# A change to a kernel

A Trainium2 kernel in raw Bass. Each change is traced through the code before it is run; then its result is given, and at the end why.

## The inputs

From the reference program:

~~~python
D_MODEL = 1024
BATCH = 1
SEQ = 256
DEPTH = 2
RET_HEADS = 8
RET_DK = 64
RET_DV = D_MODEL // RET_HEADS
RET_CHUNK = 128
RET_ROPE_BASE = 10000.0
ATT_HD = 64
ATT_HEADS = D_MODEL // ATT_HD
ATT_KV_HEADS = 4
WINDOW = 128
ATT_BLOCK = 128
ROPE_DIMS = ATT_HD // 4
ROPE_THETA = 500000.0
PEER_HEADS = 8
PEER_NKEYS = 128
PEER_EXPERTS = PEER_NKEYS * PEER_NKEYS
PEER_QDIM = 256
PEER_TOPK = 16
PEER_CHUNK = 128
EPS = 1e-6
NEG_INF = -1e30
kernel_name = "hybrid_retention_swa_peer_adaln"
_drawn_inputs = setup_inputs
def setup_inputs(seed: int = 0) -> dict:
    key = jax.random.key(seed)
    ks = jax.random.split(key, 18)
    D = D_MODEL
    in_w = 2 * RET_HEADS * RET_DK + 2 * RET_HEADS * RET_DV + ATT_HEADS * ATT_HD + 2 * ATT_KV_HEADS * ATT_HD + 2 * D
    nrm = jax.random.normal
    x = nrm(ks[0], (BATCH, SEQ, D), jnp.float32)
    c = nrm(ks[1], (BATCH, D), jnp.float32)
    positions = (jnp.arange(SEQ, dtype=jnp.int32)[None, :]
                 + jax.random.randint(ks[2], (BATCH, 1), 0, 1024, dtype=jnp.int32))
    ada_w = nrm(ks[3], (DEPTH, D, 6 * D), jnp.float32) * (0.2 * D ** -0.5)
    ada_b = nrm(ks[4], (DEPTH, 6 * D), jnp.float32) * 0.1
    norm1_g = 1.0 + 0.05 * nrm(ks[5], (DEPTH, D), jnp.float32)
    norm2_g = 1.0 + 0.05 * nrm(ks[6], (DEPTH, D), jnp.float32)
    w_in = nrm(ks[7], (DEPTH, D, in_w), jnp.float32) * D ** -0.5
    ret_gn_g = 1.0 + 0.05 * nrm(ks[8], (DEPTH, RET_HEADS * RET_DV), jnp.float32)
    sinks = 0.5 * nrm(ks[9], (DEPTH, ATT_HEADS), jnp.float32)
    w_out = nrm(ks[10], (DEPTH, D, D), jnp.float32) * D ** -0.5
    peer_wq = nrm(ks[11], (DEPTH, D, PEER_HEADS * PEER_QDIM), jnp.float32) * D ** -0.5
    peer_k1 = nrm(ks[12], (DEPTH, PEER_HEADS, PEER_NKEYS, PEER_QDIM // 2), jnp.float32) * (PEER_QDIM // 2) ** -0.5
    peer_k2 = nrm(ks[13], (DEPTH, PEER_HEADS, PEER_NKEYS, PEER_QDIM // 2), jnp.float32) * (PEER_QDIM // 2) ** -0.5
    peer_u = nrm(ks[14], (DEPTH, PEER_EXPERTS, D), jnp.float32) * D ** -0.5
    peer_v = nrm(ks[15], (DEPTH, PEER_EXPERTS, D), jnp.float32) * PEER_HEADS ** -0.5
    final_g = 1.0 + 0.05 * nrm(ks[16], (D,), jnp.float32)
    return {"x": x, "c": c, "positions": positions, "ada_w": ada_w, "ada_b": ada_b,
            "norm1_g": norm1_g, "norm2_g": norm2_g, "w_in": w_in, "ret_gn_g": ret_gn_g,
            "sinks": sinks, "w_out": w_out, "peer_wq": peer_wq, "peer_k1": peer_k1,
            "peer_k2": peer_k2, "peer_u": peer_u, "peer_v": peer_v, "final_g": final_g}
def setup_inputs(seed=0):
    import zlib
    import numpy as np
    out = dict(_drawn_inputs(seed))
    spreads = {}
    factors = {'norm1_g': 5.647, 'norm2_g': 5.557, 'ret_gn_g': 8.0, 'sinks': 32.762}
    for name, (base, spread) in spreads.items():
        noise = np.random.default_rng([zlib.crc32(name.encode()), seed]).standard_normal(out[name].shape)
        drawn = base * np.exp(spread * noise) if base else spread * noise
        out[name] = __import__('jax').numpy.asarray(drawn.astype(out[name].dtype))
    for name, factor in factors.items():
        out[name] = (out[name] * factor).astype(out[name].dtype)
    return out
~~~

## The kernel

This version passes the check below. Parts that the changes do not touch are left out, as marked.

~~~python
from contextlib import ExitStack
import concourse.bass as bass
import concourse.mybir as mybir
import numpy as np
F32 = mybir.dt.float32
F32R = mybir.dt.float32r
F16 = mybir.dt.float16
I32 = mybir.dt.int32
U32 = mybir.dt.uint32
U16 = mybir.dt.uint16
ALU = mybir.AluOpType
ACT = mybir.ActivationFunctionType
AX_X = mybir.AxisListType.X
ds = bass.ds
P = 128
D = 1024
SEQ = 256
DEPTH = 2
EPS = 1e-6
KC = D // P
# ... lines 21 to 26 left out
PH, NKEYS, TOPK = 8, 128, 16
# ... lines 28 to 36 left out
N_WOUT, N_WQ, N_U, N_V = KC, 2 * PH, NKEYS, NKEYS
B_WIN = 0
B_WOUT = B_WIN + N_WIN
B_WQ = B_WOUT + N_WOUT
B_U = B_WQ + N_WQ
B_V = B_U + N_U
N_TOKEN = C_AQ - C_RV + C_GB - C_AV
E_WIN = N_WIN - N_TOKEN
E_WQ, E_U, E_ALL = E_WIN, E_WIN + N_WQ, E_WIN + N_WQ + N_U
N_BLOCKS = B_V + N_V
LIFTED = {base + s for base in (B_WQ, N_BLOCKS, N_BLOCKS + B_WQ) for s in range(2)}
# ... lines 48 to 63 left out
ANGLE_AT = 13
PE_GROUP = 3
MOD_WIN = tuple(len(at) for at in MOD_AT)
MOD_V_AT = ((86, 92, 98, 104, 110, 116) + tuple(N_U + m for m in (4, 10, 60, 119, 120, 124)), ())
MOD_L = (MOD_FIRST, MOD_FIRST + MOD_WIN[0] + len(MOD_V_AT[0]))
assert MOD_L[1] + MOD_WIN[1] + len(MOD_V_AT[1]) == DEPTH * N_MOD
assert MOD_L[1] == N_MOD + 2 * KC and not MOD_WIN[0] % 2
# ... lines 71 to 77 stand in the diff
N_GATE = DENSE // BATCH
N_PICK = PH * TOPK
SP_GROUPS = P // N_SPARSE
SP_STEPS = -(-N_PICK // SP_GROUPS)
SP_PICKS = SP_GROUPS * SP_STEPS
SP_ROWS = SP_GROUPS * N_SPARSE
TAIL = slice(P // 2, P)
# ... lines 85 to 87 left out
TOK_AT = 7
# ... lines 89 to 113 left out
W_HFULL = NKEYS * DENSE
W_ROWS = W_HFULL + KC * DENSE
assert W_ROWS + 2 * D + 2 * SP_PICKS <= W_SCORE and SP_PICKS == N_PICK and SP_ROWS == P
UNIT_BLOCKS = 5
Q_FIRST = 7
N_EARLY = N_WQ - Q_FIRST
N_U1 = UNIT_BLOCKS * UNITS - N_EARLY
TURN_AT = N_U1 + 2
G_FIRST = N_U1 + 5
N_HALF = UNIT_BLOCKS * PH - N_EARLY
TOK_COPY_AT = N_HALF - 3
SPREAD_AT = N_HALF + 5
M_PROD = N_U1 + 6
N_PROD = N_U - M_PROD
FIRST_U = range(TOK_AT - 1, N_HALF)
# ... lines 129 to 135 stand in the diff
    return l > 0 and (4 <= m < C_RV or C_AQ <= m < C_AV or C_GB <= m < GA_RAW)
def evicted(m):
    if m >= B_WQ:
        return E_WQ + m - B_WQ
    return m - (C_AQ - C_RV) * (m >= C_AQ) - (C_GB - C_AV) * (m >= C_GB)
def covered(n):
    count = 1
    while isinstance(n, int) and n - count in RAW:
# ... lines 144 to 153 left out
def dot_at(j):
    if j < EARLY_DOTS:
        return SPREAD_AT + (N_U1 - SPREAD_AT) * j // EARLY_DOTS
    return TURN_AT + 1 + (N_U - 4 - TURN_AT) * (j - EARLY_DOTS) // (SP_STEPS - EARLY_DOTS)
# ... lines 158 to 169 left out
V_SINK = V_ADAB + DEPTH * N_MOD
V_C = V_SINK + DEPTH * AH
# ... lines 172 to 188 left out
    def wait(self, value=None):
# ... lines 190 to 200 left out
def build(nc, x, c, positions, consts, decay, mask, vectors, ada, win, wout, wq, keys, u, v, u_rows, out):
    ctx = ExitStack()
    with ctx:
# ... lines 204 to 209 left out
        h_both = sb("h_both", [P, 2, KC, SEQ], F32R)
        h_hi, h_lo = h_both[:, 0], h_both[:, 1]
        raw = sb("raw", [P, RING, D])
        w_hi = sb("w_hi", [P, 2, D], F32R)
        w_lo = sb("w_lo", [P, 2, D], F32R)
        p_both = sb("p_both", [P, 2, 2, SEQ], F32R)
# ... lines 216 to 229 left out
        acted = sb("acted", [P, 2, SEQ])
# ... lines 231 to 237 left out
        ps = ctx.enter_context(nc.psum_tensor("ps", [P, 8, 512], F32))
        trig_dram = nc.dram_tensor("trig_scratch", [P, 4 * SEQ], F32, kind="Internal").ap()
        ident, ones, iota = (con[:, a:a + P] for a in (K_ID, K_ONE, K_IOTA))
        ident_r = p_hi[:, 0, 0:P]
# ... lines 242 to 277 left out
        acts = words(0, NKEYS, DENSE)
        mixed = words(W_HFULL, D)
        h_tok = words(W_SCORE + 2 * D, D)
        h_full = words(W_HFULL, KC, DENSE)
# ... lines 282 to 296 left out
        hi_ready, lo_ready, block_done, out_taken = map(sem, ("hi_ready", "lo_ready", "block_done", "out_taken"))
# ... lines 298 to 330 left out
        ones_ready, score_used, producted = map(sem, ("ones_ready", "score_used", "producted"))
        phi_ready, plo_ready = map(sem, ("phi_ready", "plo_ready"))
        y_done, y_low, ulow_copied, sq_paired = map(sem, ("y_done", "y_low", "ulow_copied", "sq_paired"))
# ... lines 334 to 341 left out
        EV = E_ALL
        bank = lambda b: ps[:, b, :]
        E, M, Y = (0, 1), (2, 3), (4, 5, 6, 7)
        YC = (1, 0, 2, 3, 4, 5, 6, 7)
        def sq_wait(eng, q, k):
            if 0 < q < 2 * DEPTH and k >= 4:
                eng.wait_ge(sq_own, 4 * (q - 1) + k - 3)
            else:
# ... lines 350 to 355 stand in the diff
            def load(src, i, j, base, l):
                n = base + RING * i + j
                if isinstance(n, int) and n - RING in RAW:
                    sp.wait_ge(block_done, n - RING + 1)
                else:
                    ge(sp, lo_ready, n - RING + 1)
                sp.dma_start(raw[:, j, :], src(l, RING * i + j)).then_inc(raw_in[j], 16)
# ... lines 363 to 369 left out
            def swap(l, g):
                c, half = (2 * g, RDK // 2) if g < 4 else (C_AQ + 2 * (g - 4), AHD // 8)
                ge(sp, rotated, N_ROT * l + g - 1)
                sp.wait_ge(out_taken, l * EV + evicted(c + 1) + 1)
# ... lines 374 to 407 left out
            srcs = [(N_WIN, lambda l, m: win[l, m]), (N_WOUT, lambda l, m: wout[l, m]),
                    (N_WQ, lambda l, m: wq[l, m]), (N_U, lambda l, m: u[l, m]), (N_V, lambda l, m: v[l, m])]
            for l in range(DEPTH):
                base = l * N_BLOCKS
                for q, (count, src) in enumerate(srcs):
# ... lines 413 to 417 left out
                    if q == 0:
                        if l:
                            for j in range(RING):
                                load(src, 0, j, base, l)
                            sp.wait_ge(block_done, l * N_BLOCKS)
# ... lines 423 to 530 left out
        def _(act):
            st = Steps(act, act_step)
            def round_hi(n, j):
                act.wait_ge(raw_in[j], (n - j) * (16 // RING) + 16)
                ge(act, block_done, n - 3 if isinstance(n, int) and n - 2 in RAW else n - 1)
                nc.scalar.copy(w_hi[:, j % 2, :], raw[:, j, :]).then_inc(hi_ready, covered(n))
            def take(n, dst, func, m):
                act.wait_ge(block_done, n + 1)
                nc.scalar.activation(dst, bank(home(m))[:, 0:SEQ], func).then_inc(out_taken, 1)
# ... lines 540 to 562 left out
            def take_pair(q, dst):
                act.wait_ge(pair_scaled, q)
                for s in range(2):
                    nc.scalar.activation(dst[:, s, :], dst[:, s, :], ACT.Identity, bias=lift_shift[:, s:s + 1]
                                         ).then_inc(out_taken, 1)
# ... lines 568 to 600 left out
            def take_eight(n, dst):
                act.wait_ge(block_done, n + KC)
                for a in range(KC // 2):
                    nc.scalar.copy(dst[:, 2 * a:2 * a + 2, :], bank(4 + a).rearrange("p (a t) -> p a t", a=2)).then_inc(out_taken, 2)
            for l in range(DEPTH):
                norm(2 * l, SH1, l * N_BLOCKS)
                def copy_v(f):
                    act.wait_ge(block_done, l * N_BLOCKS + C_RV + 4 * (f + 1))
                    for t in range(TB):
                        nc.scalar.copy(vtok[:, t, V_HALF * f:V_HALF * (f + 1)], bank((M, E)[f][t])).then_inc(v_copied, 1)
                def copy_av():
                    act.wait_ge(block_done, l * N_BLOCKS + C_GB)
                    nc.scalar.copy(vtok[:, :, D:VW], bank(M[1]).rearrange("p (t n) -> p t n", t=TB)).then_inc(v_copied, 1)
# ... lines 614 to 653 left out
                def copy_p(b, g):
# ... lines 655 to 661 left out
                    nc.scalar.copy(o, i_).then_inc(att_copied, 1)
                def merged_hi(g):
                    act.wait_ge(merged, 4 * l + g + 1)
                    o = h_hi[:, 2 * g:2 * g + 2, :] if g else p_hi[:]
                    nc.scalar.copy(o, hf[:, 2 * g:2 * g + 2, :]).then_inc(mhi_ready, 1)
                for m in range(N_WIN):
# ... lines 668 to 675 left out
                    if wide(l, m):
                        act.wait_ge(block_done, n + 1)
                        nc.scalar.copy(pj[:, m:m + 1, :], bank(home(m))[:, SEQ:2 * SEQ]).then_inc(wide_copied, 1)
                    elif not (C_RV <= m < C_AQ or C_AV <= m < C_GB):
                        if wide(l, m - 1):
                            act.wait_ge(out_taken, l * EV + evicted(m))
# ... lines 682 to 711 left out
                    if m in (41, 42):
                        gb = pj[:, C_GB + 4 * (m - 41):C_GB + 4 * (m - 40), :]
                        act.wait_ge(out_taken, l * EV + evicted(GA_RAW))
# ... lines 715 to 720 left out
                act.wait_ge(block_done, l * N_BLOCKS + N_WIN)
                for g in (1, 2):
                    merged_hi(g)
                for k in range(N_WOUT - 1):
                    if k < N_WOUT - 2:
                        round_hi(l * N_BLOCKS + B_WOUT + k + 2, (k + 2) % RING)
                    else:
                        round_hi(l * N_BLOCKS + B_WQ + 2, 2)
# ... lines 729 to 732 left out
                norm(2 * l + 1, SH2, l * N_BLOCKS + B_WQ)
                def copy_scores(pair):
                    for g in (2 * pair, 2 * pair + 1):
                        act.wait_ge(score_ready, 8 * l + g + 1)
                        unit = PH * (g % 2) + 2 * pair
                        nc.scalar.copy(score[:, unit:unit + 2, :],
                                       bank(M[g % 2]).rearrange("p (a n) -> p a n", a=2)).then_inc(score_copied, 1)
                for m in range(N_WQ):
                    n = l * N_BLOCKS + B_WQ + m
# ... lines 742 to 744 left out
                    if m >= N_WQ - KC:
                        k = m - (N_WQ - KC)
                        act.wait_ge(h_ready, KC * (2 * l + 2))
                        nc.scalar.activation(h_full[:, k, :], hf[:, k, 0:DENSE], ACT.Identity,
# ... lines 749 to 751 left out
                def fill(g):
                    lo, hi = M_PROD + 4 * g, min(M_PROD + 4 * g + 4, N_U)
                    nc.scalar.copy(acts[:, lo:hi, :].rearrange("p m (h t) -> p (m h) t", h=2),
                                   ones[:, 0:DENSE // 2].unsqueeze(1).broadcast_to([P, 2 * (hi - lo), DENSE // 2])
                                   ).then_inc(ones_ready, 1)
                def hot(b):
                    if b >= 2:
                        act.wait_ge(gate_mat, N_GATE * l + b - 1)
                    for t in range(ACT_TOK):
                        o = hot2[:, b % 2, POOL_TOK + t, :]
                        col = b * BATCH + POOL_TOK + t
# ... lines 763 to 765 left out
                    for t in range(ACT_TOK):
                        o = hot2[:, b % 2, POOL_TOK + t, :]
                        col = b * BATCH + POOL_TOK + t
# ... lines 769 to 771 left out
                def round_pair(m, s):
                    nc.scalar.copy(pair_hi[s][:, 0:2, 0:nd], acts[:, ds(m, 2), 0:nd]).then_inc(phi_ready, 1)
                nd = DENSE
                n_fill = (N_PROD + 3) // 4
                nc.scalar.activation(small[:, 0, 3, 0:1], eps, ACT.Gelu)
                for m in range(N_U):
                    n = l * N_BLOCKS + B_U + m
                    for b in range(N_GATE):
                        if gate_after(b) - 1 == m:
                            if b == 0:
                                act.wait_ge(choices_ready, 2 * (l + 1))
                            hot(b)
                    if m == N_U - 1:
                        act.wait_ge(gate_used, N_GATE * (l + 1))
                        round_pair(V_PLAIN, 1)
# ... lines 787 to 804 stand in the diff
                        half = m - TOK_COPY_AT
                        if half == 0:
                            act.wait_ge(tok_turned, l + 1)
                            act.wait_ge(score_used, l + 1)
                        nc.scalar.copy(h_own[TAIL, 512 * half:512 * (half + 1)], bank(M[half])[TAIL]).then_inc(tok_copied, 1)
                    if 8 <= m < 8 + 4 * n_fill and m % 4 == 0:
                        fill((m - 8) // 4)
# ... lines 812 to 814 left out
                def outputs(i, end=False):
                    for j in range(RING):
                        m = RING * i + j
                        n = l * N_BLOCKS + B_V + m
                        if j % 2 == 0 and not (end and j) and not (isinstance(m, int) and m < V_PLAIN):
                            act.wait_ge(block_done, n)
# ... lines 821 to 823 left out
                        if end and j == 2 and l < DEPTH - 1:
                            round_hi(n + 4, 2)
                act.wait_ge(producted, (l + 1) * N_PROD)
                act.wait_ge(row_used, 2 * SP_STEPS * l + SP_STEPS)
                nc.scalar.activation(dots, dots, ACT.Gelu).then_inc(sp_gelu, 1)
# ... lines 829 to 832 left out
            squares(2 * DEPTH)
            root(2 * DEPTH)
        @block.vector
        def _(dve):
# ... lines 837 to 839 left out
            def low(n, j):
                dve.wait_ge(hi_ready, n + 1)
                tt(w_lo[:, j % 2, :], raw[:, j, :], w_hi[:, j % 2, :].bitcast(F32), ALU.subtract).then_inc(lo_ready, covered(n))
# ... lines 843 to 921 left out
            def scale_pair(q, n):
                dve.wait_ge(block_done, n + 2)
# ... lines 924 to 951 left out
            for l in range(DEPTH):
# ... lines 953 to 1016 left out
                def merge(g):
# ... lines 1018 to 1020 left out
                    dve.wait_ge(out_taken, l * EV + evicted(C_RG + 2 * g + 1) + 1)
# ... lines 1022 to 1037 left out
                def add_wide(m):
                    at = [j for j in range(N_WIN) if wide(l, j)].index(m)
                    dve.wait_ge(wide_copied, at + 1)
                    tt(pj[:, m, :], pj[:, m, :], bank(home(m))[:, 0:SEQ], ALU.add).then_inc(out_taken, 1)
# ... lines 1042 to 1089 left out
                for k in range(KC):
                    if k < KC - 2:
                        dve.wait_ge(mix_done, 3 * l + k // 2 + 1)
                    else:
                        dve.wait_ge(block_done, l * N_BLOCKS + B_WQ)
# ... lines 1095 to 1159 left out
                nd = DENSE
                nc.vector.tensor_copy(ident_r, ident).then_inc(ident_ready, 1)
# ... lines 1162 to 1183 left out
                def weigh(b, products):
                    if b == 0:
                        dve.wait_ge(ones_ready, (l + 1) * ((N_PROD + 3) // 4))
                        dve.wait_ge(out_taken, l * EV + E_U + M_PROD)
# ... lines 1188 to 1190 left out
                    if products:
                        dve.wait_ge(producted, l * N_PROD + products)
# ... lines 1193 to 1195 left out
                def product(m, weighed):
                    dve.wait_ge(out_taken, l * EV + E_U + m + 1)
                    if weighed:
                        dve.wait_ge(gate_used, N_GATE * l + weighed)
                    tt(acts[:, m, 0:nd], acts[:, m, 0:nd], acted[:, m % 2, 0:nd], ALU.mult).then_inc(producted, 1)
                def low_pair(m):
                    s = m // 2 % 2
                    dve.wait_ge(phi_ready, l * V_PAIRS + m // 2)
                    tt(pair_lo[s][:, 0:2, 0:nd], acts[:, m:m + 2, 0:nd], pair_hi[s][:, 0:2, 0:nd].bitcast(F32), ALU.subtract
# ... lines 1205 to 1236 left out
                def mod_beside(at):
                    if at in MOD_V_AT[l]:
                        k = MOD_V_AT[l].index(at)
                        dve.wait_ge(mod_in2[k % 2], 16 * (len(MOD_V_AT[0]) // 2 * l + k // 2 + 1))
                        mod_block(MOD_L[l] + MOD_WIN[l] + k, mod_ring2[:, k % 2, :])
                weighed = products = 0
                for m in range(N_U):
                    if n0 + m + 1 not in RAW:
                        low(n0 + m + 1, (n0 + m + 1) % RING)
                    mod_beside(m)
                    if m == N_HALF:
# ... lines 1248 to 1250 left out
                    if m == N_HALF - 4:
# ... lines 1252 to 1264 left out
                    if m == TURN_AT + 1:
                        dve.wait_ge(choice_turned, l + 1)
                        turned_gate = bank(M[1])[:, 0:SEQ]
                        us.done(nc.vector.tensor_copy(row16[:], bank(M[0])[:, SEQ:2 * SEQ]))
                        nc.vector.tensor_copy(rt[:, 1, :], bank(M[0])[:, 0:SEQ]).then_inc(choices_ready, 1)
                        us.link(ts(gate16[:, 1, :], turned_gate, GATE_SCALE, None, ALU.mult))
# ... lines 1271 to 1279 stand in the diff
                            weighed += 1
                        if gate_after(b) - 1 == m:
                            hot(b)
                    for j in range(SP_STEPS):
                        if dot_at(j) == m:
                            dot(j)
                assert weighed == N_GATE
                low_pair(V_PLAIN)
                product(N_U - 1, weighed)
                dve.wait_ge(producted, (l + 1) * N_PROD)
                n0 = l * N_BLOCKS + B_V
                def add_low(p):
                    dve.wait_ge(block_done, n0 + N_V - N_NARROW + p)
                    for k in (2 * p - 2, 2 * p - 1):
                        stt(xT[:, k, :], bank(YC[k])[:, nd:nd + SEQ], mod[:, l, G2 + k:G2 + k + 1], xT[:, k, :],
                            ALU.mult, ALU.add).then_inc(y_low, 1)
                def outputs(i, end=False):
                    for j in range(RING):
# ... lines 1298 to 1302 left out
                        if not (end and j == RING - 1) and n0 + RING * i + j + 1 not in RAW:
                            low(n0 + RING * i + j + 1, (j + 1) % RING)
                        if j % 2 == 0 and not (end and j) and RING * i + j >= V_PLAIN:
                            low_pair(RING * i + j + 2)
                        mod_beside(N_U + RING * i + j)
# ... lines 1308 to 1315 left out
                if l + 1 < DEPTH:
# ... lines 1317 to 1321 left out
                for k in range(KC):
                    if k < KC - 1:
                        dve.wait_ge(y_done, (KC - 1) * l + k + 1)
                    else:
                        dve.wait_ge(block_done, (l + 1) * N_BLOCKS)
                    to = xT[:, k, 0:nd]
                    stt(to, bank(YC[k])[:, 0:nd], mod[:, l, G2 + k:G2 + k + 1], to, ALU.mult, ALU.add).then_inc(x_ready, 1)
            rstd_chain(2 * DEPTH)
# ... lines 1330 to 1332 left out
        def _(pe):
            mm, turn = nc.tensor.matmul, nc.tensor.transpose
            def project(n, e, j, both=False, nd=SEQ, behind=2, to=None, then=None):
                s = j % 2
                pe.wait_ge(hi_ready, n + 1)
                if e is not None:
                    ge(pe, out_taken, e - behind + 1)
                full = bank(E[s] if to is None else to)
                o = full[:, 0:nd]
                for k in range(KC):
                    w = w_hi[:, s, P * k:P * (k + 1)]
                    if both:
                        mm(full.rearrange("p (a t) -> p a t", a=2), w, h_both[:, :, k, :], start=(k == 0), stop=False,
                           skip_group_check=True)
                    else:
                        mm(o, w, h_hi[:, k, 0:nd], start=(k == 0), stop=False)
                        mm(o, w, h_lo[:, k, 0:nd], start=False, stop=False)
                pe.wait_ge(lo_ready, n + 1)
                for k in range(KC):
                    last = mm(o, w_lo[:, s, P * k:P * (k + 1)], h_hi[:, k, 0:nd], start=False, stop=(k == KC - 1),
                              skip_group_check=both)
                if then:
                    last = then()
                last.then_inc(block_done, 1)
# ... lines 1357 to 1365 left out
            def project_eight():
                for k in range(KC):
                    s = k % 2
                    def part(m, w, h):
                        return mm(bank(4 + m // 2)[:, SEQ * (m % 2):SEQ * (m % 2 + 1)], w[:, s, P * m:P * (m + 1)], h[:, k, :],
                                  start=(k == 0 and m % 2 == 0 and w is w_hi and h is h_hi),
                                  stop=(k == KC - 1 and w is w_lo), skip_group_check=True)
                    pe.wait_ge(hi_ready, k + 1)
                    pe.wait_ge(hhi_ready, k + 1)
                    for m in range(KC):
                        part(m, w_hi, h_hi)
                    pe.wait_ge(h_ready, k + 1)
                    for m in range(KC):
                        part(m, w_hi, h_lo)
                    pe.wait_ge(lo_ready, k + 1)
                    for m in range(KC):
                        last = part(m, w_lo, h_hi)
                    last.then_inc(block_done, 1)
            def lifted_pair(q, n):
# ... lines 1385 to 1389 left out
                for k in range(KC):
                    pe.wait_ge(lift_ready, KC * (q - 1) + k + 1)
                    for s in range(2):
                        last = mm(bank(M[s])[:, 0:LW], raw[:, s, P * k:P * (k + 1)], lifted[:, k, :], start=(k == 0),
                                  stop=(k == KC - 1))
                        if k == KC - 1:
                            last.then_inc(block_done, 1)
                    if k == SUMS_AT:
                        square_sums(q)
            def project_pair(q, n, e):
                o = [bank(E[s])[:, 0:SEQ] for s in range(2)]
                def with_hi(s, k):
                    mm(o[s], w_hi[:, s, P * k:P * (k + 1)], h_hi[:, k, :], start=(k == 0), stop=False)
                def with_lo(s, k):
                    return mm(o[s], w_hi[:, s, P * k:P * (k + 1)], h_lo[:, k, :], start=False, stop=(k == KC - 1))
                def low_with_hi(s, k):
                    mm(o[s], w_lo[:, s, P * k:P * (k + 1)], h_hi[:, k, :], start=False, stop=False)
                pe.wait_ge(hi_ready, n + 2)
                ge(pe, out_taken, e)
                pe.wait_ge(lo_ready, n + 1)
# ... lines 1410 to 1419 left out
                with_lo(0, KC - 1).then_inc(block_done, 1)
                pe.wait_ge(lo_ready, n + 2)
                for k in range(KC):
                    low_with_hi(1, k)
                with_lo(1, KC - 1).then_inc(block_done, 1)
            def add_half(j):
                return mm(bank(EU[j % 4])[:, 0:DENSE], ident_r, p_both[:, 1, j % 2, 0:DENSE], start=False, stop=True,
                          skip_group_check=True)
            def project_wide(l, m, j, after_wide=True):
                s, n = j % 2, l * N_BLOCKS + B_U + m
                pe.wait_ge(hi_ready, n + 1)
                pe.wait_ge(out_taken, l * EV + E_U + m - 2)
                o = bank(EU[j % 4])
                for k in range(KC):
                    mm(o[:, 0:2 * DENSE].rearrange("p (a t) -> p a t", a=2), w_hi[:, s, P * k:P * (k + 1)], h_both[:, :, k, 0:DENSE],
                       start=(k == 0), stop=False, skip_group_check=True)
                pe.wait_ge(lo_ready, n + 1)
                for k in range(KC):
# ... lines 1438 to 1444 stand in the diff
                n = l * N_BLOCKS + B_U + m
                j = n % RING
# ... lines 1447 to 1453 stand in the diff
                last.then_inc(block_done, 1)
            def stage_wide(l):
                with pe.Fori(0, (N_HALF - TOK_AT) // LONG) as i:
                    for j in range(LONG):
                        project_wide(l, TOK_AT + LONG * i + j, TOK_AT + j)
            def square_sum(q, k):
                sq_wait(pe, q, k)
                last = mm(bank(E[1])[:, 0:SEQ], ones, sq[:, k, :], start=(k == 0), stop=(k == KC - 1))
# ... lines 1462 to 1472 left out
            for l in range(DEPTH):
                if l:
                    lifted_pair(2 * l, l * N_BLOCKS)
                    project_pair(2 * l, l * N_BLOCKS + 2, l * EV)
                else:
                    project_eight()
                def project_v(m):
                    n = l * N_BLOCKS + m
                    s, f, q = m % 2, (m - C_RV) // 4, (m - C_RV) % 4
                    o = [bank(b) for b in (M, E)[f]]
                    def part(t, c, w, h):
                        return mm(o[t], h[:, 2 * q + c, P * t:P * (t + 1)], w[:, s, V_HALF * c:V_HALF * (c + 1)],
                                  start=(q == 0 and c == 0 and w is w_hi and h is h_hi),
                                  stop=(q == 3 and c == 1 and w is w_lo))
                    pe.wait_ge(hi_ready, n + 1)
                    for t in range(TB):
                        if l and q == 0:
                            pe.wait_ge(out_taken, l * EV + (C_RV - 1 if f else 1) + t)
                        for c in range(2):
                            part(t, c, w_hi, h_hi)
                            part(t, c, w_hi, h_lo)
                    pe.wait_ge(lo_ready, n + 1)
                    for t in range(TB):
                        for c in range(2):
                            last = part(t, c, w_lo, h_hi)
                    last.then_inc(block_done, 1)
                def project_av(m):
                    n = l * N_BLOCKS + m
                    s, r = m % 2, m - C_AV
                    def part(t, c, w, h):
                        return mm(bank(M[1])[:, SEQ * t:SEQ * (t + 1)], h[:, 4 * r + c, P * t:P * (t + 1)],
                                  w[:, s, SEQ * c:SEQ * (c + 1)],
                                  start=(r == 0 and c == 0 and t == 0 and w is w_hi and h is h_hi),
                                  stop=(r == 1 and c == 3 and w is w_lo), skip_group_check=True)
                    pe.wait_ge(hi_ready, n + 1)
                    if r == 0:
                        pe.wait_ge(v_copied, V_COPIES * l + 4)
                    for t in range(TB):
                        for c in range(4):
                            part(t, c, w_hi, h_hi)
                            part(t, c, w_hi, h_lo)
                    pe.wait_ge(lo_ready, n + 1)
                    for t in range(TB):
                        for c in range(4):
                            last = part(t, c, w_lo, h_hi)
                    last.then_inc(block_done, 1)
                def ret_score(i):
# ... lines 1520 to 1524 left out
                    for a in range(2):
                        mm(bank(4 + a)[:, 0:SEQ], k_[half[a], 0:P], q_[half[a], :], start=True, stop=True)
# ... lines 1527 to 1618 left out
                for k in range(N_WOUT):
# ... lines 1620 to 1622 left out
                    pe.wait_ge(hi_ready, n + 1)
                    pe.wait_ge(mlo_ready, 4 * l + k // 2 + 1)
                    def part(m, which):
                        w = (w_hi, w_hi, w_lo)[which][:, s, P * m:P * (m + 1)]
                        hi, lo = (h_hi[:, k, :], h_lo[:, k, :]) if k >= 2 else (p_hi[:, k, :], p_lo[:, k, :])
                        return mm(bank(4 + m // 2)[:, SEQ * (m % 2):SEQ * (m % 2 + 1)], w, (hi, lo, hi)[which],
                                  start=begin and which == 0 and m % 2 == 0, stop=close and which == 2,
                                  skip_group_check=True)
                    if close:
                        pe.wait_ge(lo_ready, n + 1)
# ... lines 1633 to 1638 left out
                    else:
# ... lines 1640 to 1642 left out
                        pe.wait_ge(lo_ready, n + 1)
                        for m in range(KC):
                            last = part(m, 2)
                    last.then_inc(block_done, 1)
                pe.wait_ge(out_taken, l * EV + E_WIN)
                lifted_pair(2 * l + 1, l * N_BLOCKS + B_WQ)
                project_pair(2 * l + 1, l * N_BLOCKS + B_WQ + 2, l * EV + E_WQ)
                def scores(pair):
                    if pair == 0:
                        pe.wait_ge(keys_in, 16 * (l + 1))
                    pe.wait_ge(out_taken, l * EV + E_WQ + 4 * pair + 4)
                    for g in (2 * pair, 2 * pair + 1):
                        if g >= 2:
                            pe.wait_ge(score_copied, 8 * l + g - 1)
                        for a in range(4):
                            h, side, t = 2 * pair + a // 2, a % 2, g % 2
                            last = mm(bank(M[g % 2])[:, P * a:P * (a + 1)], qt[:, 2 * h + side, P * t:P * (t + 1)],
                                      kt[:, 2 * h + side, :], start=True, stop=True)
                        last.then_inc(score_ready, 1)
                for m in range(4, N_WQ):
                    project(l * N_BLOCKS + B_WQ + m, l * EV + E_WQ + m if m >= 4 else None, m % RING)
                    if m in (5, 9, 13):
                        scores((m - 5) // 4)
                for m in range(2):
                    project(l * N_BLOCKS + B_U + m, l * EV + E_U + m, m % RING, nd=DENSE)
                scores(3)
                def turn_tokens():
                    pe.wait_ge(score_copied, 8 * (l + 1))
                    pe.wait_ge(ident_ready, l + 1)
                    for k in range(KC):
                        for h in (h_hi, h_lo):
                            last = mm(bank(M[k // 4])[:, P * (k % 4):P * (k % 4 + 1)], h[:, k, SEQ - P:SEQ], ident_r,
                                      start=(h is h_hi and k % 4 == 0), stop=(h is h_lo and k % 4 == 3), skip_group_check=True)
                    last.then_inc(tok_turned, 1)
                for m in range(2, TOK_AT - 1):
                    project(l * N_BLOCKS + B_U + m, l * EV + E_U + m, m % RING, nd=DENSE)
# ... lines 1679 to 1681 left out
                def gate(b):
# ... lines 1683 to 1687 left out
                    pe.wait_ge(hot2_act, g + b + 1)
                    pe.wait_ge(hot2_pool, g + b + 1)
                    for h in range(2):
                        for t in range(BATCH // 2):
                            o = bank(2 + 2 * (b % 2) + h)[:, P * t:P * (t + 1)]
                            k = BATCH // 2 * h + t
                            for c in (1, 0):
# ... lines 1695 to 1706 stand in the diff
                        pe.wait_ge(tok_copied, 2 * (l + 1))
                        for a in range(3):
                            for t in range(TB):
                                o = bank(M[a // 2])[:, SEQ * (a % 2) + P * t:SEQ * (a % 2) + P * (t + 1)]
                                last = turn(o, res[:, a, PH * t:PH * (t + 1), :].rearrange("p a k -> p (a k)"), ident)
                        last.then_inc(choice_turned, 1)
# ... lines 1713 to 1717 left out
                nd = DENSE
                def part_y(j, c, which):
                    pp, vv = ((pair_hi, w_hi), (pair_lo, w_hi), (pair_hi, w_lo))[which]
                    return mm(bank(YC[c])[:, 0:nd], vv[:, j % 2, P * c:P * (c + 1)], pp[j // 2][:, j % 2, 0:nd],
                              start=False, stop=False, skip_group_check=True)
                def both_y(j, c):
                    return mm(bank(YC[c])[:, 0:2 * nd].rearrange("p (a t) -> p a t", a=2), w_hi[:, j % 2, P * c:P * (c + 1)],
                              (h_both[:, :, j - 2, 0:nd] if j >= 2 else p_both[:, j, :, 0:nd]), start=False, stop=False, skip_group_check=True)
                def plain_y(m, n):
# ... lines 1727 to 1729 left out
                    for c in (2, 3, 4, 5, 6, 7, 0, 1):
                        if m == 0 and c == 0:
                            pe.wait_ge(out_taken, l * EV + E_U + N_U)
                        last = mm(bank(YC[c])[:, 0:nd], raw[:, m, P * c:P * (c + 1)], acts[:, m, 0:nd], start=(m == 0), stop=False,
                                  skip_group_check=True)
                    last.then_inc(block_done, 1)
                def outputs_y(i, blocks, first=False, last_ones=False):
                    for j in range(blocks):
                        m = RING * i + j
                        n = l * N_BLOCKS + B_V + m
                        if first and j < V_PLAIN:
                            plain_y(m, n)
                            continue
                        pe.wait_ge(hi_ready, n + 1)
# ... lines 1744 to 1746 left out
                        if p >= 0:
                            held = (2 * p - 2, 2 * p - 1) if p else ()
                            for which in range(3):
                                if which == 2:
                                    pe.wait_ge(lo_ready, n + 1)
# ... lines 1752 to 1758 left out
                        else:
                            for c in (2, 3, 4, 5, 6, 7, 0, 1):
                                both_y(j, c)
                            pe.wait_ge(lo_ready, n + 1)
                            for c in range(KC):
                                last = part_y(j, c, 2)
                        last.then_inc(block_done, 1)
                def sum_mixed():
                    pe.wait_ge(row_used, 2 * SP_STEPS * (l + 1))
                    for c in range(KC):
                        mm(bank(YC[c])[:, 2 * nd:2 * nd + N_SPARSE], mixed[:, P * c:P * (c + 1)], sel[0:SP_ROWS], start=False, stop=False,
                           skip_group_check=True)
# ... lines 1771 to 1777 left out
                n = (l + 1) * N_BLOCKS - 1
                pe.wait_ge(hi_ready, n + 1)
                pe.wait_ge(lo_ready, n + 1)
                q = 2 * l + 2
                for c in range(KC):
                    for which in range(3):
                        last = part_y(RING - 1, c, which)
                    last.then_inc(block_done if c == KC - 1 else y_done, 1)
# ... lines 1786 to 1823 left out
    at, start = {}, 0
    for name, w in widths.items():
        at[name] = np.arange(start, start + w)
# ... lines 1827 to 1868 left out
~~~

## The check

Each version is built for the chip and then run in the instruction-level simulator with its race detector on. The run must end, and the outputs must be finite and agree with the reference within bounds. A version can fail by a data race, a semaphore race, a deadlock, NaN or inf, wrong values, a read of memory that it has not written, or a refusal by the build. The simulator fills memory that was never written with NaN and refuses most reads of bytes that still belong to an earlier tile.

## Change 1, to the kernel above

~~~diff
--- before.py
+++ after.py
@@ -71,7 +71,7 @@
 V_COPIES = 5
 SWAPS = 4
 BATCH = 8
-POOL_TOK, ACT_TOK = 2, 4
+POOL_TOK, ACT_TOK = 3, 3
 GATE_SCALE = 1024.0
 N_SPARSE = 64
 DENSE = SEQ - N_SPARSE
@@ -129,7 +129,9 @@
 PLAIN_U = range(N_HALF, N_U)
 assert len(FIRST_U) % LONG == 1 and LONG % 4 == 0 and N_HALF % 4 == 3
 V_PLAIN = 2
-RAW = LIFTED | {N_BLOCKS * l + B_U + m for l in range(DEPTH) for m in range(N_HALF, N_U + V_PLAIN)}
+LATE_U = range(98, 124, 2)
+LATE_BANK, MIXED_BANK = (6, 7), (0, 1)
+RAW = LIFTED | {N_BLOCKS * l + B_U + m for l in range(DEPTH) for m in range(N_HALF, N_U + V_PLAIN) if m not in LATE_U}
 V_PAIRS = (N_V - V_PLAIN) // 2
 EU = (1, 6, 7, 0)
 def wide(l, m):
@@ -350,6 +352,10 @@
                 eng.wait_ge(sq_ready, (KC + 4 * (q - 1) if q else 0) + k + 1)
         def home(m):
             return (M if m < 2 or C_AQ <= m < C_AQ + 2 else E)[m % 2]
+        def late_bank(m):
+            return bank(LATE_BANK[m // 2 % 2])
+        def plain_bank(m):
+            return bank(MIXED_BANK[m // 2 % 2] if LATE_U[0] < m < LATE_U[-1] + 2 else E[m % 2])
         block = ctx.enter_context(nc.Block())
         @block.sync
         def _(sp):
@@ -787,18 +793,24 @@
                     if n + 2 not in RAW:
                         round_hi(n + 2, (n + 2) % RING)
                     act.wait_ge(block_done, n + 1)
+                    if m in LATE_U:
+                        nc.scalar.copy(p_both[:, 1, 0:1, 0:nd], late_bank(m)[:, nd:2 * nd]).then_inc(ulow_copied, 1)
                     if m in FIRST_U:
                         nc.scalar.copy(p_both[:, 1, m % 2, 0:nd], bank(EU[m % 4])[:, nd:2 * nd]).then_inc(ulow_copied, 1)
                     if m - 1 in FIRST_U:
                         nc.scalar.activation(acts[:, m - 1:m, 0:nd], bank(EU[(m - 1) % 4])[:, 0:nd], ACT.Gelu).then_inc(out_taken, 1)
+                    if m - 1 in LATE_U:
+                        act.wait_ge(producted, l * N_PROD + m - M_PROD - 2)
+                        nc.scalar.activation(acted[:, (m - 1) % 2:(m - 1) % 2 + 1, 0:nd], late_bank(m - 1)[:, 0:nd], ACT.Gelu
+                                             ).then_inc(out_taken, 1)
                     if m < M_PROD:
                         o = acts[:, m:m + 1, 0:nd]
                     else:
-                        if m >= M_PROD + 2:
+                        if m >= M_PROD + 2 and m not in LATE_U:
                             act.wait_ge(producted, l * N_PROD + m - M_PROD - 1)
                         o = acted[:, m % 2:m % 2 + 1, 0:nd]
-                    if m not in FIRST_U:
-                        nc.scalar.activation(o, bank(E[m % 2])[:, 0:nd], ACT.Gelu).then_inc(out_taken, 1)
+                    if m not in FIRST_U and m not in LATE_U:
+                        nc.scalar.activation(o, plain_bank(m)[:, 0:nd], ACT.Gelu).then_inc(out_taken, 1)
                     if m == 2:
                         copy_scores(3)
                     if m in (TOK_COPY_AT, TOK_COPY_AT + 1):
@@ -1271,9 +1283,10 @@
                         us.link(stt(gate16[:, 0, :], turned_gate, GATE_SCALE, gate16[:, 1, :], ALU.mult, ALU.subtract))
                         ts(neg[:], rt[:, 2, 0:DENSE].rearrange("p (b t) -> p b t", t=BATCH)[:, :, POOL_TOK:POOL_TOK + ACT_TOK], -2.0, None,
                            ALU.mult).then_inc(choices_ready, 1)
-                    if m > M_PROD:
-                        product(m - 1, weighed)
-                        products += 1
+                    for at in (m - 2, m - 1):
+                        if at >= M_PROD and m == (at + 2 if at in LATE_U else at + 1):
+                            product(at, weighed)
+                            products += 1
                     for b in range(N_GATE):
                         if gate_after(b) == m - 1:
                             weigh(b, products)
@@ -1438,7 +1451,7 @@
                     last = mm(o[:, 0:DENSE], w_lo[:, s, P * k:P * (k + 1)], h_hi[:, k, 0:DENSE], start=False, stop=False,
                               skip_group_check=True)
                 if after_wide:
-                    pe.wait_ge(ulow_copied, l * len(FIRST_U) + m - FIRST_U[0])
+                    pe.wait_ge(ulow_copied, l * (len(FIRST_U) + len(LATE_U)) + m - FIRST_U[0])
                     last = add_half(j - 1)
                 last.then_inc(block_done, 1)
             def project_plain(l, m, behind=2, then=None):
@@ -1447,7 +1460,7 @@
                 pe.wait_ge(raw_in[j], (n - j) * (16 // RING) + 16)
                 pe.wait_ge(out_taken, l * EV + E_U + m - behind + 1)
                 for k in range(KC):
-                    last = mm(bank(E[m % 2])[:, 0:DENSE], raw[:, j, P * k:P * (k + 1)], h_full[:, k, :], start=(k == 0),
+                    last = mm(plain_bank(m)[:, 0:DENSE], raw[:, j, P * k:P * (k + 1)], h_full[:, k, :], start=(k == 0),
                               stop=(k == KC - 1))
                 if then:
                     last = then()
@@ -1695,12 +1708,34 @@
                                 last = mm(o, hot2h[:, b % 2, k, c, :], hot1h[:, b % 2, k // 2, :, k % 2], start=(c == 1), stop=(c == 0))
                     last.then_inc(gate_mat, 1)
                 def last_half():
-                    pe.wait_ge(ulow_copied, (l + 1) * len(FIRST_U))
+                    pe.wait_ge(ulow_copied, l * (len(FIRST_U) + len(LATE_U)) + len(FIRST_U))
                     return add_half(FIRST_U[-1])
+                def late_half(m):
+                    pe.wait_ge(ulow_copied, l * (len(FIRST_U) + len(LATE_U)) + len(FIRST_U) + LATE_U.index(m) + 1)
+                    return mm(late_bank(m)[:, 0:DENSE], ident_r, p_both[:, 1, 0, 0:DENSE], start=False, stop=True,
+                              skip_group_check=True)
+                def project_late(m):
+                    s, n = m % 2, l * N_BLOCKS + B_U + m
+                    pe.wait_ge(hi_ready, n + 1)
+                    pe.wait_ge(out_taken, l * EV + E_U + m - 3)
+                    o = late_bank(m)
+                    for k in range(KC):
+                        mm(o[:, 0:2 * DENSE].rearrange("p (a t) -> p a t", a=2), w_hi[:, s, P * k:P * (k + 1)],
+                           h_both[:, :, k, 0:DENSE], start=(k == 0), stop=False, skip_group_check=True)
+                    pe.wait_ge(lo_ready, n + 1)
+                    for k in range(KC):
+                        last = mm(o[:, 0:DENSE], w_lo[:, s, P * k:P * (k + 1)], h_hi[:, k, 0:DENSE], start=False, stop=False,
+                                  skip_group_check=True)
+                    last.then_inc(block_done, 1)
                 pe.wait_ge(hfull_ready, KC * (l + 1))
                 for m in PLAIN_U:
                     behind = m - FIRST_U[-1]
-                    project_plain(l, m, 3 if behind < 3 else 2, last_half if behind == 1 else None)
+                    if m in LATE_U:
+                        project_late(m)
+                    elif m - 1 in LATE_U:
+                        project_plain(l, m, 4, lambda: late_half(m - 1))
+                    else:
+                        project_plain(l, m, 3 if behind < 3 else 2, last_half if behind == 1 else None)
                     if m == TURN_AT:
                         pe.wait_ge(gates_ready, l + 1)
                         pe.wait_ge(score_copied, 8 * (l + 1))
~~~

### Trace

1. Hunks in order.
 - `POOL_TOK, ACT_TOK` goes from 2, 4 to 3, 3.
 - `LATE_U = range(98, 124, 2)` (13 blocks, 98 to 122) leaves `RAW`. `LATE_BANK` (6, 7) and `MIXED_BANK` (0, 1) are new.
 - `late_bank` and `plain_bank` are new.
 - ScalarE: a copy into `p_both[:, 1, 0]`, a delayed Gelu for late blocks, and other `producted` waits.
 - VectorE: the product of a late block moves one trip later.
 - TensorE: the `ulow_copied` bases grow, `project_late` and `late_half` are new, and the block after a late one uses `project_plain(l, m, 4, ...)`.

2. Token split. `BATCH` is 8. Before, Pool took 0-1 and ScalarE 2-5; now Pool takes 0-2 and ScalarE 3-5. The printed loops use `POOL_TOK + t` for `range(ACT_TOK)`, and `neg` slices `POOL_TOK:POOL_TOK + ACT_TOK`. VectorE still starts at token 6. The allocation of `neg` and Pool's loop are left out; the printed lines are consistent.

3. `RAW` and the counters. `covered(n)` counts back over `RAW`. For 100 it is 2 (blocks 99 and 100), and for 98 it is 98 plus all raw blocks back to `N_HALF`. So `hi_ready` and `lo_ready` equal n+1 after a late block, which is what `project_late` waits for. `round_hi` for 100 sees 98 outside `RAW` and waits for `block_done >= n-1`, so 98 has finished with `w_hi` slot 0. `low` follows through `hi_ready`. A load that replaces a late block in `raw` waits for `lo_ready`, which follows both readers. The staging holds.

4. Could the new order deadlock? ScalarE trip 96 rounds 98, VectorE trip 97 runs `low(98)`, and TensorE finishes 98. ScalarE trip 98 then rounds 100 and copies the low half. TensorE's block 99 waits for that copy only after its own eight matmuls. ScalarE trip 99 takes 98 and then 99. VectorE trip 100 multiplies 98 and 99. ScalarE trip 101 waits for `producted` 101 - M_PROD - 2, meaning products through 98, which are already made. Block 122 is multiplied in trip 124. No cycle appears.

5. `acted` slots. Late 100 reuses slot 0 from 98, and the count reaches product 98. Plain 101 reuses slot 1 from 99, and its `m - M_PROD - 1` reaches product 99. On VectorE the pairs (98, 99), (100, 101) keep `producted` in order. `out_taken` also stays in block order, because trip 99 increments for 98 and then for 99. Both closed.

6. `ulow_copied`. Each layer now adds `len(FIRST_U) + 13`. The bases in `project_wide`, `last_half` and `late_half` all use that sum, and `late_half(98)` waits for index 0 plus 1. The copy of 100 into `p_both[:, 1, 0]` follows `block_done` for 100, so it comes after `late_half(98)`, which ends block 99. The lambda runs inside the same trip, so its `m` is current.

7. Late banks. 98//2 = 49 is odd, so 98 uses bank 7, 100 bank 6, 102 bank 7. `project_late(102)` waits for `out_taken` E_U + 99, meaning blocks 0 to 98 are taken. The previous tenant of bank 7 is 98, so that is enough. Width is 2 × 192 = 384 fp32, within 512. The low half is copied before the Gelu of the same block, in ScalarE order. The printed gates use banks 2 to 5.

8. Plain banks inside the late range. 101 → 50 even → bank 0; 103 → 51 → bank 1; 105 → bank 0. With `behind` 4 the wait is E_U + m - 3, so blocks through m-4 are taken.
 - 103: bank 1 was last used by 99, and the wait covers 99. Good.
 - 101: bank 0 was last used by plain 96, and the wait covers through 97. Good.
 - 124: back to E[0] = bank 0, last used by 121; the wait with 2 covers through 122. Good.
 - 125: bank 1, last used by 123, covered through 123. Good.

9. The first trip, 99. `plain_bank(99)`: 99//2 = 49, so bank 1. Block 97 fails `LATE_U[0] < m`, so it uses `E[97 % 2]`, which is also bank 1. The wait for 99 is `out_taken >= E_U + 99 - 4 + 1 = E_U + 96`, so only blocks 0 to 95 are known taken. The Gelu of 97 raises the count to E_U + 98. Block 99 starts its first matmul with `start=True` into bank 1, columns 0 to 191, exactly what ScalarE trip 97 reads.

10. Does anything else order that Gelu before it?
 - `project_late(98)`: `out_taken` E_U + 95 is weaker.
 - `hi_ready` for 98 comes from ScalarE trip 96, before trip 97.
 - `lo_ready` for 98 comes from the start of VectorE trip 97. Its preceding product is 95, so it implies only E_U + 96.
 - `raw_in` for 99: its load waits for `block_done` of 95.
 - `late_half` waits for the ScalarE copy of trip 98, which does follow the Gelu of 97, but `then()` is called after the eight matmuls into bank 1.
 - A gate after 98 would wait on `hot2_act`; the matching `hot(b)` is in ScalarE trip 97, before that trip's Gelu. VectorE's `hot` there follows product 96 only. The call site and some waits of `gate` are left out; nothing printed there reaches 97.
So the pair is unordered, in both layers.

11. Is it a real conflict? TensorE writing and ScalarE reading one bank and quadrant is a collision by the Trainium skill's PSUM page, which also says the hardware does not arbitrate. Usually block 98's 24 matmuls give ScalarE time, so values may well stay right, but no semaphore supplies the order and the race detector is on.

12. Weighing. Staging, counters, `acted` slots, late banks and the exit from the range hold. The entry does not: `behind` 4 fits the steady alternation of banks 0 and 1, while block 99 inherits bank 1 from 97, two blocks back. Expected failure: a data race on PSUM bank 1 between the Gelu of block 97 and the first matmul of block 99. The remaining doubt is an ordering wait in unprinted lines.

Verdict before the run: it fails with a data race (chance of passing: 12 in 100).

### Result

The version failed with a data race.

~~~text
PsumBankConflict: PSUM bank conflict (core 0): PE WRITE(ps) and the earlier Activation READ(ps) both use PSUM bank 1, partitions 0-31, and nothing orders them: the earlier instruction is Activation instruction #547 and engine PE is only synchronized with Activation instructions through #546.
Prior Instruction I-4000 : ACT Activation wait:S[producted]>=19 out=[dt.float32@acted_set+256:[[512, 128], [1, 192]]] in=[dt.float32@ps_set+512:[[4096, 128], [1, 192]], 0, 1, 0] func=ActivationFunctionType.Gelu  update:S[out_taken]++1
Current Instruction I-14771 :  PE Matmult wait:S[out_taken]>=154 out=[dt.float32@ps_set+512:[[4096, 128], [1, 192]]] in=[dt.float32@big_set+24576:[[32768, 128], [1, 192]], dt.float32@raw_set+3072:[[4096, 128], [1, 128]]] start_tensor_calc=True stop_tensor_calc=False tile_size=(128, 128) tile_position=(0, 0) 
~~~

## Trying a fix

Step 9 found this fault. Activation #547 is the Gelu of block 97, reading bank 1; `I-14771` is block 99's first matmul there, whose own wait `out_taken>=154` is `behind` 4, two blocks short. The argument 4 on the `m - 1 in LATE_U` branch needs 2 for block 99.

~~~diff
--- before.py
+++ after.py
@@ -1734,5 +1734,5 @@
                         project_late(m)
                     elif m - 1 in LATE_U:
-                        project_plain(l, m, 4, lambda: late_half(m - 1))
+                        project_plain(l, m, 2 if m - 1 == LATE_U[0] else 4, lambda: late_half(m - 1))
                     else:
                         project_plain(l, m, 3 if behind < 3 else 2, last_half if behind == 1 else None)
~~~

Block 99 now waits for `out_taken` of E_U + 98, the increment of block 97's own Gelu. That Gelu needs only block 97 and earlier products, and `late_half(98)` already waits for a later ScalarE copy, so no cycle is added. Blocks 101 to 123 keep 4, which covers their previous tenants. The risk is a second fault in left-out lines, such as Pool's share of the tokens or a reuse of `h_both`. Chance of passing: 82 in 100.

The patched version passed the check.

The pass confirms that the longer wait of block 99 closes the race and that no second fault shows in the simulator; the patched version was not run on a chip. It cures the fault and adds no more order than needed: E_U + 98 is the first count that includes the Gelu of 97. Given up is the overlap of block 99's matmuls with that Gelu. The change otherwise stands, and the printed waits of the other plain blocks show no second place to mend.

## Why change 1 failed

The rule is that TensorE's first write to a reused bank must be ordered after the bank's last reader on another engine where the two share a quadrant, as they do here. Here `plain_bank` picks the bank, and the `out_taken` wait set by `behind` has to supply that order. Before the change, `E[m % 2]` reused a bank every second block and `behind` 2 matched that distance.

A chip is exposed too: the PSUM page says such a meeting in one bank and quadrant raises `PSUM_COLLISION`. Whether the two overlap there was not run.

The trace in hindsight. The forecast was right, by the real cause: step 9 found the pair 97 and 99, and step 10 the missing order.

Step 11 is false in "block 98's 24 matmuls": `project_late` issues 8 wide and 8 low ones, 16.

Step 10 rested on left-out gate lines. The result closes the doubt in step 12 that an unprinted wait might order the pair: TensorE was synchronized only up to the instruction before the Gelu. "In both layers" in step 10 follows from the code, but the message names one pair only. Step 2 rested on Pool's unprinted loop, and the pass of the patched version with the same token split supports it.

To carry over. When a change remaps PSUM banks for a range of blocks or loosens the wait distance there, check the first blocks inside and just after the range: find each bank's last reader and whether the wait's count includes it or another wait orders it before the write.
